# A change to a kernel

A Trainium2 kernel in Tile. Each change is traced through the code before it is run; then its result is given, and at the end why.

## The inputs

From the reference program:

~~~python
D_MODEL = 1024
BATCH = 1
SEQ = 256
DEPTH = 2
N_EVEN = (DEPTH + 1) // 2
N_ODD = DEPTH // 2
A_WIDTH = D_MODEL // 2
A_HEADS = 4
A_HEAD_DIM = A_WIDTH // A_HEADS
MLSTM_CHUNK = 128
CONV_WIDTH = 5
B_WIDTH = D_MODEL - A_WIDTH
B_GROUPS = 4
B_GROUP_DIM = B_WIDTH // B_GROUPS
SGU_CHUNK = 128
AB_IN = 4 * A_WIDTH + 4 * A_HEADS + 2 * B_WIDTH
C_HEADS = 16
C_NOPE = 64
C_ROPE = 32
C_V = 64
Q_LORA = 384
KV_LORA = 256
C_IN = Q_LORA + KV_LORA + C_ROPE
ROPE_BASE = 10000.0
Q_BLOCK = 128
D_FF = 4 * D_MODEL
EPS = 1e-6
DEPTH_2 = 1
N_HEADS = 16
HEAD_DIM = D_MODEL // N_HEADS
N_MIXERS = 2
CHUNK = 64
LEFT_CHUNKS = 8
BAND = (LEFT_CHUNKS + 1) * CHUNK
REL_CLIP = 128
N_REL = (CHUNK - 1) + REL_CLIP + 1
D_FF_2 = int(math.ceil(D_MODEL * 8 / 3 / 256) * 256)
N_A_LAYERS = (DEPTH_2 + N_MIXERS - 1) // N_MIXERS
RMS_EPS = 1e-6
_drawn_inputs = setup_inputs
def setup_inputs(seed=0):
    out = dict(first_inputs(seed))
    for name, value in second_inputs(seed + 1).items():
        if name != "x":
            out[name + "_2"] = value
    return out
def setup_inputs(seed=0):
    import zlib
    import numpy as np
    out = dict(_drawn_inputs(seed))
    spreads = {}
    factors = {'ab_norm': 2.903,
     'ab_head_g': 7.141,
     'ab_v_g': 7.022,
     'ab_bs': 7.614,
     'c_norm': 8.0,
     'c_q_g': 8.0,
     'c_kv_g': 8.0,
     'g_pre_mix_2': 3.263,
     'g_post_mix_2': 3.514,
     'g_pre_ffn_2': 3.67,
     'g_post_ffn_2': 4.847}
    for name, (base, spread) in spreads.items():
        noise = np.random.default_rng([zlib.crc32(name.encode()), seed]).standard_normal(out[name].shape)
        drawn = base * np.exp(spread * noise) if base else spread * noise
        out[name] = __import__('jax').numpy.asarray(drawn.astype(out[name].dtype))
    for name, factor in factors.items():
        out[name] = (out[name] * factor).astype(out[name].dtype)
    return out
~~~

## The kernel

This version passes the check below. Parts that the changes do not touch are left out, as marked.

~~~python
import math
from contextlib import ExitStack, nullcontext
import numpy as np
import concourse.bass as bass
import concourse.tile as tile
from concourse import mybir
from concourse._compat import with_exitstack
F32 = mybir.dt.float32
F32R = mybir.dt.float32r
BF16 = mybir.dt.bfloat16
I32 = mybir.dt.int32
AF = mybir.ActivationFunctionType
ALU = mybir.AluOpType
AX = mybir.AxisListType.X
P = 128
T = 256
D = 1024
KB = D // P
NH = 16
BLK = 16
DFF = 4096
DFF2 = 2816
EPS = 1e-6
# ... lines 24 to 30 stand in the diff
for _name, _w in (
    ("ab_norm", 8), ("c_norm", 8), ("ffn_norm0", 8), ("ffn_norm1", 8), ("final_norm", 8),
    ("g_pre_mix", 8), ("g_pre_ffn", 8),
    ("q_g", 3), ("kv_g", 2), ("conv", 40), ("head_g", 4), ("v_g", 4),
    ("freq", 1), ("sign", 1),
):
    _COLS[_name] = (_n, _w)
    _n += _w
NCOLS = _n
_TWO_PI = 2.0 * math.pi
def spread(ap, axis, n):
    shape = list(ap.shape)
    shape[axis] = n
    return ap.broadcast_to(shape)
def _parts(v, bits, n):
    out = []
    for _ in range(n):
# ... lines 48 to 50 left out
        out.append(p)
# ... lines 52 to 54 left out
PI_SAFE = float(np.nextafter(np.float32(math.pi), np.float32(0)))
ON_POOL = {"w_qk01": (1,), "w_qk23": (1,), "w_vb": (1,), "w_u": (1,), "w_oa": (1,), "w_ab_out": (1,),
           "w_cin": (2,), "w_uq": (1,), "w_uv": (0,), "w_c_out": (2, 3),
           "w1_1": (0, 1), "w_o2": (1, 2, 3)}
class Later:
    def __init__(self):
        self.now, self.q, self.n = 0.0, [], 0
    def __call__(self, dt, fn):
        self.n += 1
        self.q.append((self.now + dt, self.n, fn))
        self.q.sort(key=lambda e: e[:2])
    def tick(self, dt):
        self.now += dt
        while self.q and self.q[0][0] <= self.now:
            self.q.pop(0)[2]()
    def flush(self):
        while self.q:
            self.q.pop(0)[2]()
class Stream:
    RAW = 3
    BUFS = 4
    def __init__(self, tc, later, raw_pool, hl_pool, items, on_pool=()):
        nc = tc.nc
        self.tc, self.behind = tc, None
        self.on_pool = set(on_pool)
        self.nc, self.later, self.raw_pool, self.hl_pool, self.items = nc, later, raw_pool, hl_pool, items
        self.raw, self.hl, self.todo = {}, {}, {}
        self.n_dma = self.n_split = self.n_use = self.n_plan = 0
    def dma(self, parts=1, between=None):
# ... lines 84 to 89 left out
        for j in range(parts):
            s = slice(j * w // parts, (j + 1) * w // parts)
# ... lines 92 to 97 left out
    def split(self):
# ... lines 99 to 118 left out
        for n, s in enumerate(parts):
            steps.append(lambda s=s: h(s))
            steps.append(lambda s=s, last=n == len(parts) - 1: l(s, last))
        self.todo[i] = steps
    def step(self, i):
# ... lines 124 to 127 left out
        if self.todo[i]:
            self.todo[i].pop(0)()
# ... lines 130 to 133 left out
    def get(self):
        i = self.n_use
        self.n_plan = max(self.n_plan, i + 1)
        self.force(i)
        self.n_use += 1
        return self.hl.pop(i)
    def done(self, held=1, t=0.3):
        while self.n_plan < min(self.n_use + self.BUFS - held, len(self.items)):
            i = self.n_plan
            self.n_plan += 1
            for _ in range(2 * self.parts(i)):
                self.later(t, lambda i=i: self.step(i))
                t += 2.5 / self.parts(i)
@with_exitstack
def block_kernel(ctx, tc, a, out):
# ... lines 149 to 151 left out
    keep = ctx.enter_context(tc.tile_pool(name="keep", bufs=1))
    rawp = ctx.enter_context(tc.tile_pool(name="rawp", bufs=Stream.RAW))
    gap = ctx.enter_context(tc.tile_pool(name="gap", bufs=1))
    hlp = ctx.enter_context(tc.tile_pool(name="hlp", bufs=Stream.BUFS))
# ... lines 156 to 162 left out
    def mmt():
        return mm.tile([P, 512], F32, tag="mm", name="mm")
    def auxt():
        return aux.tile([P, 512], F32, tag="aux", name="aux")
    head = keep.tile([P, NCOLS + KB * T], F32, name="head")
    cols = head[:, 0:NCOLS]
    x = head[:, NCOLS:].rearrange("p (k t) -> p k t", k=KB)
    ident = keep.tile([P, P], F32, name="ident")
    ones = keep.tile([P, P], F32, name="ones")
    ones_r = keep.tile([P, P], F32R, name="ones_r")
    nhalf = keep.tile([P, 8], F32, name="nhalf")
    warm = keep.tile([P, 1], F32, name="warm")
    r_col = [keep.tile([P, 2], F32, name=f"r_col{i}") for i in range(2)]
    rbc = [keep.tile([P, T], F32, name=f"rbc{i}") for i in range(2)]
    s_acc = [keep.tile([P, T], F32, name=f"s_acc{i}") for i in range(2)]
    gfp = keep.tile([P, KB], F32, name="gfp")
    keep.tile([P, PAD_X], F32, name="pad_x")
# ... lines 180 to 192 stand in the diff
        if n == "w_cin":
            items[-1] = items[-1][:, 0:KB * P]
        on_pool += [first + i for i in ON_POOL.get(n, ())]
    later = Later()
    S = Stream(tc, later, rawp, hlp, items, on_pool)
    def load_x(k0, k1):
        c = slice(NCOLS + k0 * T if k0 else 0, NCOLS + k1 * T)
        nc.sync.dma_start(head[:, c], a["head"][:, c])
    parts = {0: (0, 1), 1: (1, 2), 2: (2, 4), 4: (4, 6), 6: (6, 8)}
    for i in range(2):
        S.dma(parts=4, between=lambda j, i=i: load_x(*parts[4 * i + j]) if 4 * i + j in parts else None)
    S.dma()
    dve.memset(ones, 1.0)
    pool.memset(nhalf, -0.5)
    pool.tensor_copy(ones_r, ones)
    ps = auxt()
    for _ in range(WARM_UP):
        pe.matmul(ps[:, 0:P], ones, ones, start=True, stop=True)
    act.activation(warm, ones[:, 0:1], AF.Exp)
    def sel(t, src, fill, base, cm, step, cmp):
        pool.affine_select(t, src, pattern=[[step, t.shape[-1]]], compare_op=cmp, fill=fill,
                           base=base, channel_multiplier=cm)
    sel(ident, ones, 0.0, 0, 1, -1, ALU.is_equal)
# ... lines 216 to 221 stand in the diff
    def per_k(t, n=KB):
        return [t[:, k] for k in range(n)]
    XH, XL = per_k(xh), per_k(xl)
    state = {}
    def split_x(k, src, scale):
        act.activation(xh[:, k], src, AF.Copy, scale=scale)
        dve.scalar_tensor_tensor(xl[:, k], src, scale, xh[:, k].bitcast(F32), op0=ALU.mult,
                                 op1=ALU.subtract)
    def split_lo(k, g):
        dve.scalar_tensor_tensor(xl[:, k], x[:, k], col(g, k), xh[:, k].bitcast(F32), op0=ALU.mult,
                                 op1=ALU.subtract)
    def stat(k, src, acc, last=KB - 1, scale=1.0):
        if k == 0:
            act.activation(acc, src, AF.Square, scale=scale)
        else:
            sq = tmp.tile([P, T], F32, tag="sq", name="sq", bufs=3)
            act.activation(sq, src, AF.Square, scale=scale)
            state["sum"] = (dve if k == last else pool).tensor_tensor(acc, acc, sq, op=ALU.add)
    def colsum(acc):
        ps = auxt()
        for tt in range(2):
            pe.matmul(ps[:, tt:tt + 1], acc[:, tt * P:(tt + 1) * P], ones[:, 0:1], start=True, stop=True)
        return ps[:, 0:2]
    def rsq(dst, ps, inv_n, eps=EPS):
        v = tmp.tile([P, 2], F32, tag="v2", name="v2")
        dve.tensor_scalar(v, ps, inv_n, eps, op0=ALU.mult, op1=ALU.add)
        pool.tensor_tensor(dst, v, nhalf[:, 0:2], op=ALU.pow)
    def diag(c2, scale=None):
        dg = tmp.tile([P, 2, 2, P], F32R, tag="dg", name="dg", bufs=2)
        for tt in range(2):
            c, h = c2[:, tt:tt + 1], dg[:, 0, tt]
            if scale is not None:
                cs = tmp.tile([P, 1], F32, tag="cs", name="cs")
                dve.tensor_scalar(cs, c, scale, None, op0=ALU.mult)
                c = cs
            dve.tensor_scalar(h, ident, c, None, op0=ALU.mult)
            dve.scalar_tensor_tensor(dg[:, 1, tt], ident, c, h.bitcast(F32), op0=ALU.mult, op1=ALU.subtract)
        return dg
    def spread_rows(dst, dg):
        ps = auxt()
        for i in range(2):
            pe.matmul(ps[:, 0:T], ones_r, dg[:, i].rearrange("p a b -> p (a b)"), start=i == 0, stop=i == 1)
        S.behind = act.activation(dst, ps[:, 0:T], AF.Copy)
    def bcast(dst, c2, scale=None, dt=0.0):
        dg = diag(c2, scale)
        if dt:
            later(dt, lambda: spread_rows(dst, dg))
        else:
            spread_rows(dst, dg)
    def thin(w, g):
        o = _COLS[g][0]
        ws = tmp.tile([P, T], F32, tag="rs", name="ws").rearrange("p (k c) -> p k c", k=KB)
        dve.tensor_tensor(ws, w, spread(cols[:, o:o + KB].unsqueeze(2), 2, 32), op=ALU.mult)
        ps = auxt()
# ... lines 276 to 279 left out
        later.tick(1.0)
        return ps[:, 0:T]
    def three(ps, wh, wl, h, l, start, stop):
        pe.matmul(ps, wh, h, start=start, stop=False)
        pe.matmul(ps, wh, l, start=False, stop=False)
        pe.matmul(ps, wl, h, start=False, stop=stop)
        later.tick(0.33)
    def tgemm(h, l, nk, nm, evac, group=2, bpc=BLK, lead=0, ks=None, pre=None, psums={}):
        m = 0
        if lead:
            nch = lead * nk // BLK
            chs = [S.get() for _ in range(nch)]
            pss = [None] * lead
            ks = ks or list(range(nk))
            for j, k in enumerate(ks):
                if pre and j in pre:
                    pre[j]()
                for i in range(lead):
                    if j == 0:
                        pss[i] = mmt()
                    c, b = divmod(i * nk + k, BLK)
                    wh, wl = chs[c]
                    s = slice(b * P, (b + 1) * P)
                    three(pss[i][:, 0:T], wh[:, s], wl[:, s], h[k], l[k], j == 0, j == nk - 1)
            for i in range(lead):
                evac(i, pss[i][:, 0:T].rearrange("p (a b) -> p a b", a=1))
            S.done()
            m = lead
        b = 0
        wh = wl = None
        while m < nm:
            g = min(group, nm - m)
            ps = psums.get(m, mmt)().rearrange("p (a b) -> p a b", a=2)
            for i in range(g):
                for k in range(nk):
                    if b == bpc:
                        S.done()
                        b = 0
                    if b == 0:
                        wh, wl = S.get()
                    s = slice(b * P, (b + 1) * P)
                    three(ps[:, i], wh[:, s], wl[:, s], h[k], l[k], k == 0, k == nk - 1)
                    b += 1
            evac(m, ps[:, 0:g])
            if b == bpc:
                S.done()
                b = 0
            m += g
        if b:
            S.done()
    def mgemm(h, l, nk, evac, per=4, apart=False, hook=None):
        pss = [mmt() for _ in range(2)]
        n = nk // per
        def part(tt, k, w):
            wh, wl = w
            s = slice(k % per * 512, (k % per + 1) * 512)
            ts = slice(tt * P, (tt + 1) * P)
# ... lines 337 to 360 left out
    def tgemm_tok(h, l, nk, evac, psum, hook=None):
        pss = [[psum() for _ in range(2)] for _ in range(2)]
        def part(tt, n, k, w):
            wh, wl = w
            ts, ns = slice(tt * P, (tt + 1) * P), slice((k % 2 * 2 + n) * 512, (k % 2 * 2 + n + 1) * 512)
# ... lines 366 to 383 left out
        S.done(held=2)
        for tt in range(2):
# ... lines 386 to 389 left out
    def residual(m, ps, acc, g):
        for i in range(ps.shape[1]):
            k = m + i
            dve.tensor_tensor(x[:, k], ps[:, i], x[:, k], op=ALU.add)
            stat(k, x[:, k], acc)
            split_x(k, x[:, k], col(g, k))
# ... lines 396 to 403 left out
    def ffn(acc_in, acc_out, g_next, extra=None, side=None):
        with tc.tile_pool(name="ffn", bufs=1) as fp:
# ... lines 406 to 426 left out
    with tc.tile_pool(name="ab", bufs=1) as ap:
# ... lines 428 to 504 left out
        def gates_scan():
# ... lines 506 to 508 left out
            for tt in range(2):
                ts = slice(tt * P, (tt + 1) * P)
# ... lines 511 to 516 left out
        def gates_tok():
            pm = auxt()
            for tt in range(2):
                ts = slice(tt * P, (tt + 1) * P)
# ... lines 521 to 539 left out
        def gates_E(hd):
# ... lines 541 to 545 left out
            for i in range(2):
                j = hd + i
                a0, a1 = a_t[:, 0, j:j + 1], a_t[:, 1, j:j + 1]
                if j < 4:
                    act.activation(E[:, j, 0:2], pm[:, i].rearrange("p (a b) -> p a b", a=2), AF.Exp, scale=-1.0,
                                   bias=a0)
                    act.activation(E[:, j, 2], pm[:, i, P:T], AF.Exp, scale=-1.0, bias=a1)
                else:
                    act.activation(E[:, j, 0], pm[:, i, 0:P], AF.Exp, scale=-1.0, bias=a0)
                    act.activation(E[:, j, 1:3], pm[:, i].rearrange("p (a b) -> p a b", a=2), AF.Exp, scale=-1.0,
                                   bias=a1)
# ... lines 557 to 584 left out
        with tc.tile_pool(name="mix", bufs=2) as mp:
# ... lines 586 to 596 left out
            def ml_scores(h):
# ... lines 598 to 601 left out
                sc = P ** -0.5
# ... lines 603 to 686 left out
            mctx = tc.manual_schedule(engines={mybir.EngineType.PE})
            mctx.__enter__()
            tgemm(XH, XL, KB, 4, qk_evac)
            tgemm(XH, XL, KB, 4, lambda m, ps: qk_evac(4 + m, ps))
# ... lines 691 to 696 left out
            mgemm(XH, XL, KB, vb_evac)
            mctx.__exit__(None, None, None)
# ... lines 699 to 701 left out
            tgemm(XH, XL, KB, 4, u_evac)
            yah = ap.tile([P, 2, 4, T], F32R, tag="E", name="yah")
            YH = per_k(yah[:, 0], 4) + per_k(ybh, 4)
            YL = per_k(yah[:, 1], 4) + per_k(ybl, 4)
# ... lines 706 to 710 left out
            tgemm(XH, XL, KB, 4, oa_evac)
            for h in range(2, 4):
                later((2.0, 2.7)[h - 2], lambda h=h: ha(h))
            tgemm(YH, YL, KB, 8, lambda m, ps: residual(m, ps, s_acc[1], "ffn_norm0"), lead=4,
                  ks=[4, 5, 6, 7, 0, 1, 2, 3])
        cpool.__exit__(None, None, None)
    def rope_tables(fp):
# ... lines 718 to 725 left out
        dve.tensor_scalar(nf, ang, 1.0 / _TWO_PI, MAGIC, op0=ALU.mult, op1=ALU.add)
        dve.tensor_scalar(nf, nf, MAGIC, None, op0=ALU.subtract)
        dve.tensor_scalar(nh, nf, 1.0 / 2048, MAGIC, op0=ALU.mult, op1=ALU.add)
        dve.tensor_scalar(nh, nh, MAGIC, 2048.0, op0=ALU.subtract, op1=ALU.mult)
        dve.tensor_tensor(nf, nf, nh, op=ALU.subtract)
        for c in PI_PARTS:
            for n_ in (nh, nf):
                dve.scalar_tensor_tensor(ang, n_, -c, ang, op0=ALU.mult, op1=ALU.add)
        dve.tensor_scalar(ang, ang, PI_SAFE, -PI_SAFE, op0=ALU.min, op1=ALU.max)
        act.activation(nf, ang, AF.Abs)
        dve.tensor_scalar(nf, nf, -1.0, math.pi / 2, op0=ALU.mult, op1=ALU.add)
        act.activation(sinT, ang, AF.Sin)
        act.activation(cosT, nf, AF.Sin)
        dve.tensor_scalar(sinT, sinT, col("sign", 0), None, op0=ALU.mult)
        act.activation(warm, cosT[:, 0:1], AF.Exp)
# ... lines 741 to 755 stand in the diff
        srq = ap.tile([P, 2], F32, name="srq")
        nsrq = ap.tile([P, 2], F32, name="nsrq")
        pst = {"kv": auxt(), "q": auxt()}
        wkr = mp.tile([P, KB, 32], F32, tag="wkr", name="wkr", bufs=1)
        act.dma_start(wkr, a["w_ckr"])
        def c_stat(key):
            for tt in range(2):
                pe.matmul(pst[key][:, tt:tt + 1], state[key][:, tt * P:(tt + 1) * P], ones[:, 0:1],
                          start=True, stop=True)
        def lat_rms(dst, key, n):
            c_stat(key)
            t = mp.tile([P, 2], F32, tag="lr", name="lr")
            dve.tensor_tensor(t, pst[key][:, 0:2], r2, op=ALU.mult)
            dve.tensor_scalar(t, t, 1.0 / n, EPS, op0=ALU.mult, op1=ALU.add)
            pool.tensor_tensor(t, t, nhalf[:, 0:2], op=ALU.pow)
            dve.tensor_tensor(dst, t, r_col[0], op=ALU.mult)
        def rq_chain():
            lat_rms(rq, "q", 384)
            pool.tensor_scalar(srq, rq, 96.0 ** -0.5, None, op0=ALU.mult)
# ... lines 775 to 799 stand in the diff
                    state[key] = sq
                else:
                    n = mp.tile([P, T], F32, tag="sqa", name="sqa", bufs=2)
# ... lines 803 to 925 stand in the diff
    def final_evac(m, ps, rb):
        for i in range(ps.shape[1]):
            k = m + i
            t = tmp.tile([P, T], F32, tag="rs", name="rs")
            dve.tensor_tensor(t, ps[:, i], rb, op=ALU.mult)
            dve.tensor_tensor(x[:, k], t, x[:, k], op=ALU.add)
            split_x(k, x[:, k], gfp[:, k:k + 1])
            stat(k, x[:, k], s_acc[0])
            stat(k, x[:, k], s_acc[1], scale=col("final_norm", k))
    ffn(s_acc[1], None, None, extra=final_evac)
    def post_norm(tt):
        v = tmp.tile([P, 1], F32, tag="v1", name="v1")
        dve.tensor_scalar(v, ss[:, tt, 0:1], ss[:, tt, 1:2], EPS, op0=ALU.add, op1=ALU.add)
        pool.tensor_tensor(r1[:, tt:tt + 1], v, nhalf[:, 0:1], op=ALU.pow)
    b2 = ctx.enter_context(tc.tile_pool(name="b2", bufs=1))
    xt = b2.tile([P, 2, D], F32, name="xt")
# ... lines 942 to 946 left out
    def row(i):
        t = b2.tile([P, D], F32, tag="row", name="row")
        act.dma_start(t, a["rows"][:, i].broadcast_to([P, D]))
        return t
    fin_row = row(0)
    def square(src, acc, scale):
        sq = tmp.tile([P, 512], BF16, tag="sq", name="junk", bufs=3)
        act.activation(sq, src, AF.Square, scale=scale, accum_out=acc)
    RD = D ** -0.5
    with tc.tile_pool(name="cra", bufs=1) as ap, tc.tile_pool(name="crt", bufs=2) as mp:
        LX = 383
        er = ap.tile([NH, LX + 192], F32, tag="v", name="er")
        ext, rel = er[:, 0:LX], er[:, LX:]
        B = ap.tile([P, NH, T], F32, name="B")
        act.dma_start(rel, a["rel_rev"])
        pool.tensor_copy(ext[:, 0:127], spread(rel[:, 0:1], 1, 127))
        pool.tensor_copy(ext[:, 127:319], rel)
        pool.tensor_copy(ext[:, 319:383], spread(rel[:, 191:192], 1, 64))
        dext = dram.tile([NH, LX], F32, name="dext")
        act.dma_start(dext, ext)
        for q in range(4):
            src = dext[:, 0:T]
            act.dma_start(B[32 * q:32 * q + 32], bass.AP(
                tensor=src.tensor, offset=src.offset + 127 - 32 * q - 31, ap=[[1, 32], [LX, NH], [1, T]]))
        qT = [ap.tile([P, T], F32, tag="q", name="qT", bufs=8) for _ in range(8)]
        kT = [ap.tile([P, T], F32, tag="k", name="kT", bufs=8) for _ in range(8)]
        v = ap.tile([P, 2, D], F32, tag="v", name="v")
        yh, yl = [None] * KB, [None] * KB
        R = ap.tile([P, 2], F32, name="R")
        def qk_chain():
            rf = r_col[0]
            c0, c1 = colsum(s_acc[0]), colsum(s_acc[1])
            rsq(rf, c0, 1.0 / D)
            t = mp.tile([P, 2], F32, tag="lr", name="lr")
            dve.tensor_tensor(t, rf, rf, op=ALU.mult)
            dve.tensor_tensor(t, t, c1, op=ALU.mult)
            rsq(R, t, 1.0 / D)
            dve.tensor_tensor(R, R, rf, op=ALU.mult)
            bcast(rbc[1], R, scale=0.125, dt=3.3)
            bcast(rbc[0], R, dt=4.3)
        def x_tok(tt, b):
            ps = auxt()
# ... lines 989 to 1009 left out
        tgemm(XH, XL, KB, 16, qk_out, lead=4, psums={4: auxt})
        st_p, st_t = {}, {}
        QS = (slice(0, P), slice(P, 3 * P))
        KS = (slice(0, P), slice(0, T))
        HALF = (slice(0, 64), slice(64, P))
        def sc(j):
            pss = [auxt(), auxt()]
            for qt in range(2):
                for i, rr in enumerate(HALF):
                    pe.matmul(pss[i][:, QS[qt]], qT[j][rr, qt * P:(qt + 1) * P], kT[j][rr, KS[qt]],
                              start=True, stop=True)
            later.tick(0.65)
            mx = mp.tile([P, 4], F32, tag="mx", name="mx", bufs=3)
            nm = mp.tile([P, 4], F32, tag="nm", name="nm", bufs=3)
            sm = mp.tile([P, 4], F32, tag="sm", name="sm", bufs=5)
            prs = []
            for i in range(2):
                pr = mp.tile([P, 3 * P], F32, tag="pr", name="pr", bufs=10)
                prs.append(pr)
                for qt in range(2):
                    c = 2 * i + qt
                    dve.tensor_tensor_reduce(pr[:, QS[qt]], pss[i][:, QS[qt]], B[:, 2 * j + i, P * (1 - qt):T],
                                             op0=ALU.add, op1=ALU.max, scale=1.0, scalar=-3.0e38,
                                             accum_out=mx[:, c:c + 1])
            dve.tensor_scalar(nm, mx, -1.0, None, op0=ALU.mult)
            for i in range(2):
                for qt in range(2):
                    c = 2 * i + qt
                    S.behind = act.activation(prs[i][:, QS[qt]], prs[i][:, QS[qt]], AF.Exp, bias=nm[:, c:c + 1],
                                              accum_out=sm[:, c:c + 1])
            st_p[j] = (prs, sm)
        def nrm(j):
            prs, sm = st_p[j]
            dve.reciprocal(sm, sm)
            for i in range(2):
                for qt in range(2):
                    c = 2 * i + qt
                    (pool if i else dve).tensor_scalar(prs[i][:, QS[qt]], prs[i][:, QS[qt]], sm[:, c:c + 1], None,
                                                       op0=ALU.mult)
        def tr(j):
            prs, sm = st_p.pop(j)
            st_t[j] = []
            for i in range(2):
                ps = auxt()
                for n in range(3):
                    pe.transpose(ps[:, n * P:(n + 1) * P], prs[i][:, n * P:(n + 1) * P], ident)
                pT = mp.tile([P, 3 * P], F32, tag="pT", name="pT", bufs=4)
                (act.activation(pT, ps[:, 0:3 * P], AF.Copy) if i else dve.tensor_copy(pT, ps[:, 0:3 * P]))
                st_t[j].append(pT)
            later.tick(0.65)
        def pv(j):
            pTs = st_t.pop(j)
            o = auxt()
            for kt in range(2):
                for i, rr in enumerate(HALF):
                    pe.matmul(o[rr, kt * P:T], v[:, kt, (2 * j + i) * 64:(2 * j + i + 1) * 64],
                              pTs[i][:, T * kt:T + P * kt], start=kt == 0, stop=kt == 1)
            later.tick(0.65)
            yh[j] = ap.tile([P, T], F32R, tag="q", name="yh", bufs=8)
            yl[j] = ap.tile([P, T], F32R, tag="k", name="yl", bufs=8)
            S.behind = act.activation(yh[j], o[:, 0:T], AF.Copy)
            dve.tensor_tensor(yl[j], o[:, 0:T], yh[j].bitcast(F32), op=ALU.subtract)
        def attend(s):
            for j in range(NH // 2):
                if s == 2 * j + 9:
                    pv(j)
            for j in range(NH // 2):
                if s == 2 * j + 7:
                    tr(j)
            for j in range(NH // 2):
                if s == 2 * j + 2:
                    nrm(j)
                if s == 2 * j:
                    sc(j)
        def v_evac(n):
            return lambda tt, ps: act.activation(v[:, tt, n * 512:(n + 1) * 512], ps, AF.Copy, scale=R[:, tt:tt + 1])
        mctx = tc.manual_schedule(engines={mybir.EngineType.PE})
        mctx.__enter__()
        mgemm(XH, XL, KB, v_evac(0), hook=attend)
        mgemm(XH, XL, KB, v_evac(1), hook=lambda k: attend(8 + k))
# ... lines 1090 to 1105 left out
        def x_feat(tt, b):
            ps = auxt()
            ts = slice(tt * P, (tt + 1) * P)
# ... lines 1109 to 1120 left out
        tgemm_tok(yh, yl, KB, wo_evac, mmt, hook=lambda s: attend(16 + s))
    with tc.tile_pool(name="swi", bufs=1) as ap, tc.tile_pool(name="swt", bufs=2) as mp:
# ... lines 1123 to 1140 left out
        def gu_feat(tt):
            ps = auxt()
            ts = slice(tt * P, (tt + 1) * P)
# ... lines 1144 to 1155 left out
        mgemm(XH, XL, KB, gate_tok, apart=True)
        mctx.__exit__(None, None, None)
        mgemm(XH, XL, KB, up_tok, apart=True)
        tgemm(XH, XL, KB, 2 * NF - 8, lambda m, ps: gu_out(4 + m // 2, ps[:, 0], ps[:, 1]))
        ffn_row = row(2)
        def down_evac(tt, n, ps):
            ns = slice(n * 512, (n + 1) * 512)
# ... lines 1163 to 1167 left out
            if n:
                for b in range(2):
                    bs = slice(b * 512, (b + 1) * 512)
                    y = ap.tile([P, 512], F32, tag="y", name="y", bufs=4)
                    dve.scalar_tensor_tensor(y, mg[:, tt, bs], r1[:, tt:tt + 1], xt[:, tt, bs],
                                             op0=ALU.mult, op1=ALU.add)
                    (nc.sync if b else act).dma_start(out[:, tt, bs], y)
        tgemm_tok(per_k(hh, NF), per_k(hl, NF), NF, down_evac, auxt)
def _blocks(w, bpc=BLK):
    k, m = w.shape
    b = w.reshape(k // P, P, m // P, P).transpose(2, 0, 1, 3).reshape(-1, P, P)
    n = b.shape[0] // bpc
    return np.ascontiguousarray(b.reshape(n, bpc, P, P).transpose(0, 2, 1, 3).reshape(n, P, bpc * P))
def _rows(w, per=4):
    k, m = w.shape
    b = w.reshape(k // P // per, per, P, m // 512, 512).transpose(3, 0, 2, 1, 4)
    return np.ascontiguousarray(b.reshape(-1, P, per * 512))
def _full(w):
    k, m = w.shape
    return np.ascontiguousarray(w.reshape(k // P // 2, 2, P, m).transpose(0, 2, 1, 3).reshape(-1, P, 2 * m))
def _flat(w):
    k, m = w.shape
    return np.ascontiguousarray(w.reshape(k // P, P, m).transpose(1, 0, 2).reshape(P, -1))
def _thin(w):
    o = np.zeros((P, KB, 32), w.dtype)
    o[:, :, :w.shape[1]] = w.reshape(KB, P, -1).transpose(1, 0, 2)
    return o
def _col(v):
    return v.reshape(-1, P).T
def _layout(i):
    f = np.float32
    i = {k: np.asarray(v) for k, v in i.items()}
    o = {}
    xt = i["x"][0].T.reshape(KB, P, T).transpose(1, 0, 2)
    o["pos"] = np.ascontiguousarray(i["positions"].astype(np.int32).reshape(1, T))
# ... lines 1203 to 1205 left out
    qkp = np.concatenate([np.r_[512 + h * P:512 + h * P + P, h * P:h * P + P] for h in range(4)])
    o["w_qk01"] = _blocks(w[:, :1024][:, qkp[:512]])
    o["w_qk23"] = _blocks(w[:, :1024][:, qkp[512:]])
    o["w_va"] = _rows(w[:, 1024:1536])
    o["w_oa"] = _blocks(w[:, 1536:2048])
    o["w_u"] = _blocks(w[:, 2064:2576])
    o["w_vb"] = _rows(w[:, 2576:3088])
    o["w_ab_out"] = _blocks(i["ab_w_out"][0])
    o["gate_b"] = np.ascontiguousarray(i["ab_gate_b"][0][gperm].reshape(1, 16))
    o["bs"] = np.ascontiguousarray(i["ab_bs"][0].reshape(1, 4, P))
    o["wsT"] = np.ascontiguousarray(i["ab_ws"][0].transpose(2, 0, 1))
    for l in range(2):
        o[f"w1_{l}"] = _blocks(i["ffn_w1"][l])
        o[f"w2_{l}"] = _blocks(i["ffn_w2"][l])
    w = i["c_w_in"][0]
    cin = np.concatenate([w[:, 384:640], w[:, 0:384]], axis=1)
    b = cin.reshape(KB, P, 5, P).transpose(2, 0, 1, 3).reshape(-1, P, P)
    b = np.concatenate([b, np.zeros((8, P, P), f)])
# ... lines 1224 to 1234 stand in the diff
    o["w_o2"] = _full(i["w_o_2"][0])
    gu = np.stack([i["w_gate_2"][0].reshape(D, -1, P), i["w_up_2"][0].reshape(D, -1, P)], axis=2)
    o["w_gu4"] = np.concatenate([_rows(i["w_gate_2"][0][:, :512]), _rows(i["w_up_2"][0][:, :512])])
    o["w_gu"] = _blocks(gu[:, 4:].reshape(D, 2 * DFF2 - 1024))
    o["w_down"] = _full(i["w_down_2"][0])
    o["rows"] = np.ascontiguousarray(np.stack([i["final_norm"], i["g_post_mix_2"][0], i["g_post_ffn_2"][0]])[None])
    o["rel_rev"] = np.ascontiguousarray(i["rel_bias_2"][0][:, ::-1])
    freq = (f(10000.0) ** (-np.arange(16, dtype=f) / f(16))).astype(f)
    sign = np.r_[-np.ones(16, f), np.ones(16, f)]
    parts = {
        "ab_norm": _col(i["ab_norm"][0]), "c_norm": _col(i["c_norm"][0]),
        "ffn_norm0": _col(i["ffn_norm"][0]), "ffn_norm1": _col(i["ffn_norm"][1]),
        "final_norm": _col(i["final_norm"]), "g_pre_mix": _col(i["g_pre_mix_2"][0]),
        "g_pre_ffn": _col(i["g_pre_ffn_2"][0]), "q_g": _col(i["c_q_g"][0]), "kv_g": _col(i["c_kv_g"][0]),
        "conv": i["ab_conv"][0][:, qkp].reshape(40, P).T, "head_g": _col(i["ab_head_g"][0]),
        "v_g": _col(i["ab_v_g"][0]), "freq": np.tile(freq, 8)[:, None], "sign": np.tile(sign, 4)[:, None],
    }
    o["head"] = np.ascontiguousarray(np.concatenate([parts[n] for n in _COLS] + [xt.reshape(P, -1)], axis=1).astype(f))
    return o
def _build(nc, arrays):
# ... lines 1255 to 1257 left out
    out = nc.dram_tensor("out_0_dram", (P, 2, D), F32, kind="ExternalOutput").ap()
    with tile.TileContext(nc, schedule_with_timeline_sim=True) as tc:
        block_kernel(tc, args, out)
def kernel(**inputs):
# ... lines 1262 to 1268 left out
    return np.ascontiguousarray(y.transpose(1, 0, 2)).reshape(1, T, D)
~~~

## The check

Each version is built for the chip and then run in the instruction-level simulator with its race detector on. The run must end, and the outputs must be finite and agree with the reference within bounds. A version can fail by a data race, a semaphore race, a deadlock, NaN or inf, wrong values, a read of memory that it has not written, or a refusal by the build. The simulator fills memory that was never written with NaN and refuses most reads of bytes that still belong to an earlier tile. Tile gives a tile its slot at its first write; tiles of one tag take their slots in the order in which the code first writes them, while other ready work may be reordered; a deadlock over slots is found when the kernel is built. The race detector takes semaphore waits and drains, with what follows from them, as order. Queue order serves between TensorE's matmuls and transposes, except in the row-tile case below; on another engine it does not order a compute instruction's write after an earlier compute instruction's read, whatever the distance. It also counts as data races, when nothing orders them, two engines on one PSUM bank and 32-partition quadrant, reads included; two matmuls from different row tiles of one tiling mode into one bank and quadrant; and two Pool instructions in which different Q7 cores both read or both write the same 16 partitions, the cores being counted from each operand's start partition. A wait on an engine's compute instruction covers its earlier compute instructions. Most reads of SBUF or PSUM bytes last written under another tensor's name are refused, padding included.

## Change 1, to the kernel above

~~~diff
--- before.py
+++ after.py
@@ -24,7 +24,7 @@
 BIG = 1.0e30
 AHEAD = 300
 PAD_X = 1216 // 4
-PAD_W = 4800 // 4
+PAD_W = 4800 // 4 - P
 WARM_UP = 8
 _COLS = {}
 _n = 0
@@ -180,13 +180,14 @@
     xh = keep.tile([P, KB, T], F32R, name="xh")
     xl = keep.tile([P, KB, T], F32R, name="xl")
     fold = gap.tile([P, 32], F32, name="fold")
+    fold4 = gap.tile([P, P], F32, name="fold4")
     cosT = gap.tile([P, T], F32, name="cosT")
     sinT = gap.tile([P, T], F32, name="sinT")
     gap.tile([P, PAD_W], F32, name="pad_w")
     items = []
     on_pool = []
     for n in ("w_va", "w_qk01", "w_qk23", "w_vb", "w_u", "w_oa", "w_ab_out", "w1_0", "w2_0", "w_cin",
-              "w_uq", "w_uk", "w_uv", "w_c_out", "w1_1", "w2_1", "w_qk2", "w_v2",
+              "w_uq", "w_uk", "w_uv", "w_uq2", "w_c_out", "w1_1", "w2_1", "w_qk2", "w_v2",
               "w_o2", "w_gu4", "w_gu", "w_down"):
         first = len(items)
         items += [a[n][i] for i in range(a[n].shape[0])]
@@ -216,6 +217,8 @@
     pool.tensor_tensor(fold, ident[:, 0:32], ident[:, 32:64], op=ALU.add)
     for i in range(2, 4):
         pool.tensor_tensor(fold, fold, ident[:, 32 * i:32 * i + 32], op=ALU.add)
+    for i in range(4):
+        pool.tensor_copy(fold4[:, 32 * i:32 * i + 32], fold)
     def col(name, j):
         o = _COLS[name][0] + j
         return cols[:, o:o + 1]
@@ -741,15 +744,16 @@
     ffn(s_acc[1], s_acc[0], "c_norm", side=(30.0, rope_tables))
     with tc.tile_pool(name="mla", bufs=1) as ap:
         mpc = tc.tile_pool(name="mlt", bufs=2)
-        mp = mpc.__enter__()
-        ckv = mp.tile([P, 2, T], F32, tag="ckv", name="ckv", bufs=1)
         ch = ap.tile([P, 5, T], F32R, name="ch")
         cl = ap.tile([P, 5, T], F32R, name="cl")
-        qT = ap.tile([96, NH, T], F32, name="qT")
-        kT = ap.tile([96, NH, T], F32, name="kT")
+        qn = [ap.tile([P, 2, T], F32, tag="q", name="qn", bufs=4) for _ in range(4)]
+        kn = [ap.tile([P, 2, T], F32, tag="k", name="kn", bufs=4) for _ in range(4)]
+        qr = ap.tile([P, 4, T], F32, name="qr")
+        kr = ap.tile([P, T], F32, name="kr")
         v = ap.tile([P, 2, D], F32, name="v")
-        yh = ap.tile([P, KB, T], F32R, name="yh")
-        yl = ap.tile([P, KB, T], F32R, name="yl")
+        yh, yl = [None] * KB, [None] * KB
+        pT_ = [ap.tile([P, 2, T], F32, name=f"pT{i}") for i in range(3)]
+        mp = mpc.__enter__()
         r2 = ap.tile([P, 2], F32, name="r2")
         rq = ap.tile([P, 2], F32, name="rq")
         rkv = ap.tile([P, 2], F32, name="rkv")
@@ -775,25 +779,16 @@
             pool.tensor_scalar(nsrq, rq, -(96.0 ** -0.5), None, op0=ALU.mult)
         def rkv_chain():
             lat_rms(rkv, "kv", 256)
-            bcast(rbc[1], rkv, dt=2.0)
-            later(2.1, kv_split)
-        def kv_split():
-            for j in range(2):
-                dve.tensor_tensor(ckv[:, j], ckv[:, j], rbc[1], op=ALU.mult)
-                act.activation(ch[:, j], ckv[:, j], AF.Copy)
-                dve.tensor_tensor(cl[:, j], ckv[:, j], ch[:, j].bitcast(F32), op=ALU.subtract)
+            bcast(rbc[1], rkv, dt=4.0)
         def c_evac(m, ps):
             for i in range(ps.shape[1]):
                 j = m + i
                 kv = j < 2
                 g = col("kv_g", j) if kv else col("q_g", j - 2)
                 sq = tmp.tile([P, T], F32, tag="sq", name="sq", bufs=3)
-                if kv:
-                    act.activation(ckv[:, j], ps[:, i], AF.Copy, scale=g)
-                else:
-                    act.activation(ch[:, j], ps[:, i], AF.Copy, scale=g)
-                    dve.scalar_tensor_tensor(cl[:, j], ps[:, i], g, ch[:, j].bitcast(F32), op0=ALU.mult,
-                                             op1=ALU.subtract)
+                act.activation(ch[:, j], ps[:, i], AF.Copy, scale=g)
+                dve.scalar_tensor_tensor(cl[:, j], ps[:, i], g, ch[:, j].bitcast(F32), op0=ALU.mult,
+                                         op1=ALU.subtract)
                 act.activation(sq, ps[:, i], AF.Square)
                 key = "kv" if kv else "q"
                 if j in (0, 2):
@@ -803,123 +798,197 @@
                     pool.tensor_tensor(n, state[key], sq, op=ALU.add)
                     state[key] = n
                 if j == 1:
-                    later(2.0, rkv_chain)
+                    later(3.7, rkv_chain)
                 if j == 4:
-                    later(3.5, rq_chain)
+                    later(6.0, rq_chain)
         def c_chain():
             rsq(r_col[0], colsum(s_acc[0]), 1.0 / D)
             dve.tensor_tensor(r2, r_col[0], r_col[0], op=ALU.mult)
             bcast(rbc[0], r_col[0], dt=2.5)
         later(3.3, c_chain)
         tgemm(XH, XL, KB, 5, c_evac, lead=4, psums={4: auxt})
+        SHUF = [(i + 16) % 32 for i in range(32)]
         kr4 = tmp.tile([P, T], F32, tag="rs", name="kr4")
+        mctx = tc.manual_schedule(engines={mybir.EngineType.PE})
+        mctx.__enter__()
         act.activation(kr4, thin(wkr, "c_norm"), AF.Copy)
-        pk = auxt()
-        pe.matmul(pk[0:32, 0:T], fold, kr4, start=True, stop=True)
-        SHUF = [(i + 16) % 32 for i in range(32)]
-        kr = mp.tile([32, T], F32, tag="kr", name="kr", bufs=1)
-        dve.tensor_tensor(kr, pk[0:32, 0:T], rbc[0][0:32], op=ALU.mult)
-        k2 = mp.tile([32, T], F32, tag="k2", name="k2", bufs=1)
-        dve.stream_shuffle(k2, kr, SHUF)
-        pool.tensor_tensor(kr, kr, cosT[0:32], op=ALU.mult)
-        dve.tensor_tensor(k2, k2, sinT[0:32], op=ALU.mult)
-        dve.tensor_tensor(kr, kr, k2, op=ALU.add)
-        nc.sync.dma_start(kT[64:96], spread(kr.unsqueeze(1), 1, NH))
-        def uq_evac(m, ps):
-            if m < 4:
-                for i in range(2):
-                    qs = mp.tile([P, T], F32, tag="qs", name="qs")
-                    q2 = mp.tile([P, T], F32, tag="q2", name="q2")
-                    act.activation(qs, ps[:, i], AF.Copy)
-                    dve.stream_shuffle(q2, qs, SHUF)
-                    pool.tensor_tensor(qs, qs, cosT, op=ALU.mult)
-                    dve.tensor_tensor(q2, q2, sinT, op=ALU.mult)
-                    for j in range(4):
-                        rr = slice(32 * j, 32 * j + 32)
-                        (dve if j < 2 else pool).tensor_tensor(qT[64:96, 4 * (m + i) + j], qs[rr], q2[rr], op=ALU.add)
-            else:
-                h = 2 * (m - 4)
-                q4 = qT[0:64, h:h + 4].rearrange("p (a b) t -> p a b t", b=2)
-                act.activation(q4[:, :, 0], ps[0:64], AF.Copy)
-                act.activation(q4[:, :, 1], ps[64:128], AF.Copy)
-        tgemm(per_k(ch, 5)[2:5], per_k(cl, 5)[2:5], 3, 12, uq_evac, bpc=12)
-        def uk_evac(m, ps):
-            h = 2 * m
-            k4 = kT[0:64, h:h + 4].rearrange("p (a b) t -> p a b t", b=2)
-            act.activation(k4[:, :, 0], ps[0:64], AF.Copy)
-            dve.tensor_copy(k4[:, :, 1], ps[64:128])
-        tgemm(per_k(ch, 5)[0:2], per_k(cl, 5)[0:2], 2, 8, uk_evac)
+        def key_rope():
+            pk = auxt()
+            pe.matmul(pk[:, 0:T], fold4, kr4, start=True, stop=True)
+            k2 = mp.tile([P, T], F32, tag="k2", name="k2", bufs=1)
+            dve.tensor_tensor(kr, pk[:, 0:T], rbc[0], op=ALU.mult)
+            dve.stream_shuffle(k2, kr, SHUF)
+            pool.tensor_tensor(kr, kr, cosT, op=ALU.mult)
+            dve.tensor_tensor(k2, k2, sinT, op=ALU.mult)
+            dve.tensor_tensor(kr, kr, k2, op=ALU.add)
+        def tiles(w, b0, h, l, nk, n):
+            ps = mmt().rearrange("p (a b) -> p a b", a=2)
+            wh, wl = w
+            for i in range(n):
+                for k in range(nk):
+                    s = slice((b0 + i * nk + k) * P, (b0 + i * nk + k + 1) * P)
+                    three(ps[:, i], wh[:, s], wl[:, s], h[k], l[k], k == 0, k == nk - 1)
+            return ps
+        CK, CL = per_k(ch, 5), per_k(cl, 5)
+        def q_rope(w, g):
+            ps = tiles(w, 6 * g, CK[2:5], CL[2:5], 3, 2)
+            qs = qr[:, 2 * g:2 * g + 2]
+            q2 = mp.tile([P, 2, T], F32, tag="q2", name="q2")
+            act.activation(qs, ps, AF.Copy)
+            for i in range(2):
+                dve.stream_shuffle(q2[:, i], qs[:, i], SHUF)
+                pool.tensor_tensor(qs[:, i], qs[:, i], cosT, op=ALU.mult)
+                dve.tensor_tensor(q2[:, i], q2[:, i], sinT, op=ALU.mult)
+                dve.tensor_tensor(qs[:, i], qs[:, i], q2[:, i], op=ALU.add)
+        def q_nope(w, g):
+            S.behind = act.activation(qn[g], tiles(w, 6 * (g % 2), CK[2:5], CL[2:5], 3, 2), AF.Copy)
+        def k_nope(w, g):
+            ps = tiles(w, 4 * g, CK[0:2], CL[0:2], 2, 2)
+            for i in range(2):
+                dve.tensor_tensor(kn[g][:, i], ps[:, i], rbc[1], op=ALU.mult)
+        def values(w, n, tt):
+            ts = slice(tt * P, (tt + 1) * P)
+            ps = mmt()
+            wh, wl = w
+            for k in range(2):
+                s = slice(k * D + n * 512, k * D + n * 512 + 512)
+                pe.matmul(ps, ch[:, k, ts], wh[:, s], start=k == 0, stop=False)
+                pe.matmul(ps, ch[:, k, ts], wl[:, s], start=False, stop=False)
+                pe.matmul(ps, cl[:, k, ts], wh[:, s], start=False, stop=k == 1)
+            later.tick(1.3)
+            act.activation(v[:, tt, n * 512:(n + 1) * 512], ps, AF.Copy, scale=rkv[:, tt:tt + 1])
+        w = S.get()
+        q_rope(w, 0)
+        key_rope()
+        q_rope(w, 1)
+        S.done()
+        w = S.get()
+        q_nope(w, 0)
+        q_nope(w, 1)
+        S.done()
+        wk = S.get()
+        k_nope(wk, 0)
+        k_nope(wk, 1)
         later.flush()
         mpc.__exit__(None, None, None)
         mpc = tc.tile_pool(name="mls", bufs=2)
         mp = mpc.__enter__()
         st_p, st_t = {}, {}
-        def sc(h):
-            ps = mmt().rearrange("p (a b) -> p a b", a=2)
+        HALF = (slice(0, 64), slice(64, P))
+        def sc(a):
+            pss = [auxt().rearrange("p (a b) -> p a b", a=2) for _ in range(4)]
+            for p in range(2):
+                for qt in range(2):
+                    for i, rr in enumerate(HALF):
+                        pe.matmul(pss[2 * p + i][:, qt], qn[a][rr, p, qt * P:(qt + 1) * P], kn[a][rr, p],
+                                  start=qt == 0, stop=False)
             for qt in range(2):
-                pe.matmul(ps[:, qt], qT[:, h, qt * P:(qt + 1) * P], kT[:, h], start=True, stop=True)
-            mx = mp.tile([P, 2], F32, tag="mx", name="mx", bufs=3)
-            sm = mp.tile([P, 2], F32, tag="sm", name="sm", bufs=4)
-            pr = mp.tile([P, 2, T], F32, tag="pr", name="pr", bufs=4)
-            dve.tensor_reduce(mx, ps, axis=AX, op=ALU.max)
-            dve.tensor_tensor(mx, mx, nsrq, op=ALU.mult)
-            for qt in range(2):
-                S.behind = act.activation(pr[:, qt], ps[:, qt], AF.Exp, scale=srq[:, qt:qt + 1],
-                                          bias=mx[:, qt:qt + 1], accum_out=sm[:, qt:qt + 1])
-            st_p[h] = (pr, sm)
-        def nrm(h):
-            pr, sm = st_p[h]
+                for i in range(4):
+                    rr = slice(32 * i, 32 * i + 32)
+                    pe.matmul(pss[i][:, qt], qr[rr, a, qt * P:(qt + 1) * P], kr[rr], start=False, stop=qt == 1)
+            later.tick(2.6)
+            for p in range(2):
+                mx = mp.tile([P, 2, 2], F32, tag="mx", name="mx", bufs=3)
+                sm = mp.tile([P, 2, 2], F32, tag="sm", name="sm", bufs=8)
+                prs = [mp.tile([P, 2, T], F32, tag="pr", name="pr", bufs=16) for _ in range(2)]
+                for i in range(2):
+                    dve.tensor_reduce(mx[:, i], pss[2 * p + i], axis=AX, op=ALU.max)
+                dve.tensor_tensor(mx, mx, spread(nsrq.unsqueeze(1), 1, 2), op=ALU.mult)
+                for i in range(2):
+                    for qt in range(2):
+                        S.behind = act.activation(prs[i][:, qt], pss[2 * p + i][:, qt], AF.Exp,
+                                                  scale=srq[:, qt:qt + 1], bias=mx[:, i, qt:qt + 1],
+                                                  accum_out=sm[:, i, qt:qt + 1])
+                st_p[2 * a + p] = (prs, sm)
+        def nrm(j):
+            prs, sm = st_p[j]
             dve.reciprocal(sm, sm)
-            for qt in range(2):
-                dve.tensor_scalar(pr[:, qt], pr[:, qt], sm[:, qt:qt + 1], None, op0=ALU.mult)
-        def tr(h):
-            pr, sm = st_p.pop(h)
-            ps = auxt().rearrange("p (a b) -> p a b", a=2)
+            for i in range(2):
+                for qt in range(2):
+                    (pool if i else dve).tensor_scalar(prs[i][:, qt], prs[i][:, qt], sm[:, i, qt:qt + 1], None,
+                                                       op0=ALU.mult)
+        def tr(j):
+            prs, sm = st_p.pop(j)
+            st_t[j] = []
+            for i in range(2):
+                ps = auxt().rearrange("p (a b) -> p a b", a=2)
+                for kt in range(2):
+                    for qt in range(2):
+                        pe.transpose(ps[:, kt, qt * P:(qt + 1) * P], prs[i][:, qt, kt * P:(kt + 1) * P], ident)
+                pT = pT_[(2 * j + i) % 3]
+                (act.activation(pT, ps, AF.Copy) if i else dve.tensor_copy(pT, ps))
+                st_t[j].append(pT)
+            later.tick(0.9)
+        def pv(j):
+            pTs = st_t.pop(j)
+            o = auxt()
             for kt in range(2):
-                for qt in range(2):
-                    pe.transpose(ps[:, kt, qt * P:(qt + 1) * P], pr[:, qt, kt * P:(kt + 1) * P], ident)
-            pT = mp.tile([P, 2, T], F32, tag="pT", name="pT", bufs=2)
-            (act.activation(pT, ps, AF.Copy) if h % 2 else dve.tensor_copy(pT, ps))
-            st_t[h] = pT
-        def pv(h):
-            pT = st_t.pop(h)
-            if h % 2 == 0:
-                state["o"] = auxt()
-            o = state["o"]
-            rr = slice(64 * (h % 2), 64 * (h % 2) + 64)
-            for kt in range(2):
-                pe.matmul(o[rr, 0:T], v[:, kt, h * 64:(h + 1) * 64], pT[:, kt], start=kt == 0, stop=kt == 1)
-            if h % 2:
-                j = h // 2
-                act.activation(yh[:, j], o[:, 0:T], AF.Copy)
-                dve.tensor_tensor(yl[:, j], o[:, 0:T], yh[:, j].bitcast(F32), op=ALU.subtract)
-        def attend(i):
-            if 0 <= i - 3 < NH:
-                tr(i - 3)
-            if 0 <= i - 4 < NH:
-                pv(i - 4)
-            if 0 <= i - 1 < NH:
-                nrm(i - 1)
-            if i < NH:
-                sc(i)
-        wh, wl = S.get()
-        for n in range(2):
-            for tt in range(2):
-                ts = slice(tt * P, (tt + 1) * P)
-                ps = auxt()
-                for k in range(2):
-                    s = slice(k * D + n * 512, k * D + n * 512 + 512)
-                    pe.matmul(ps, ch[:, k, ts], wh[:, s], start=k == 0, stop=False)
-                    pe.matmul(ps, ch[:, k, ts], wl[:, s], start=False, stop=False)
-                    pe.matmul(ps, cl[:, k, ts], wh[:, s], start=False, stop=k == 1)
-                act.activation(v[:, tt, n * 512:(n + 1) * 512], ps, AF.Copy)
-                if n + tt:
-                    attend(n + n * tt + (1 - n) * (tt - 1))
+                for i, rr in enumerate(HALF):
+                    pe.matmul(o[rr, 0:T], v[:, kt, (2 * j + i) * 64:(2 * j + i + 1) * 64], pTs[i][:, kt],
+                              start=kt == 0, stop=kt == 1)
+            later.tick(0.9)
+            if j % 2 == 0:
+                state["yh"] = ap.tile([P, 2, T], F32R, tag="q", name="yh", bufs=4)
+                state["yl"] = ap.tile([P, 2, T], F32R, tag="k", name="yl", bufs=4)
+            yh[j], yl[j] = state["yh"][:, j % 2], state["yl"][:, j % 2]
+            S.behind = act.activation(yh[j], o[:, 0:T], AF.Copy)
+            dve.tensor_tensor(yl[j], o[:, 0:T], yh[j].bitcast(F32), op=ALU.subtract)
+        sc(0)
+        wv = S.get()
+        values(wv, 0, 0)
+        nrm(0)
+        nrm(1)
+        sc(1)
+        values(wv, 0, 1)
+        w = S.get()
+        nrm(2)
+        nrm(3)
+        q_nope(w, 2)
+        k_nope(wk, 2)
+        k_nope(wk, 3)
+        S.done(held=3)
+        sc(2)
+        values(wv, 1, 0)
+        q_nope(w, 3)
+        S.done(held=2)
+        nrm(4)
+        nrm(5)
+        sc(3)
+        tr(0)
+        values(wv, 1, 1)
         S.done()
-        for i in range(3, NH):
-            attend(i)
-        tgemm(per_k(yh), per_k(yl), KB, 8, lambda m, ps: residual(m, ps, s_acc[1], "ffn_norm1"), lead=4,
-              pre={0: lambda: attend(16), 1: lambda: attend(17), 3: lambda: attend(18), 5: lambda: attend(19)})
+        nrm(6)
+        nrm(7)
+        pv(0)
+        tr(1)
+        pss = [mmt().rearrange("p (a b) -> p a b", a=2) for _ in range(4)]
+        def c_out(w, m, k):
+            wh, wl = w
+            s = slice((k % 2 * KB + m) * P, (k % 2 * KB + m + 1) * P)
+            three(pss[m // 2][:, m % 2], wh[:, s], wl[:, s], yh[k], yl[k], k == 0 and m % 2 == 0,
+                  k == KB - 1 and m % 2 == 1)
+        for k in range(6):
+            if k % 2 == 0:
+                w = S.get()
+            for n in range(2):
+                if n:
+                    (tr(k + 2) if k + 2 < 8 else None)
+                else:
+                    pv(k + 1)
+                for m in range(4 * n, 4 * n + 4):
+                    c_out(w, m, k)
+            if k % 2:
+                S.done()
+        w = S.get()
+        for g in range(4):
+            if g == 0:
+                pv(7)
+            for m in (2 * g, 2 * g + 1):
+                for k in (6, 7):
+                    c_out(w, m, k)
+            residual(2 * g, pss[g], s_acc[1], "ffn_norm1")
+        S.done()
+        mctx.__exit__(None, None, None)
         mpc.__exit__(None, None, None)
     o1, o2 = _COLS["final_norm"][0], _COLS["g_pre_mix"][0]
     dve.tensor_tensor(gfp, cols[:, o1:o1 + 8], cols[:, o2:o2 + 8], op=ALU.mult)
@@ -1224,11 +1293,12 @@
     o["w_cin"] = np.ascontiguousarray(b.reshape(3, BLK, P, P).transpose(0, 2, 1, 3).reshape(3, P, BLK * P))
     o["w_ckr"] = _thin(w[:, 640:672])
     w = i["c_w_uq"][0].reshape(384, NH, 96)
-    o["w_uq"] = _blocks(np.concatenate([w[:, :, 64:].reshape(384, 512), w[:, :, :64].reshape(384, 1024)], axis=1), 12)
+    uq = _blocks(np.concatenate([w[:, :, 64:].reshape(384, 512), w[:, :, :64].reshape(384, 1024)], axis=1), 12)
+    o["w_uq"], o["w_uq2"] = np.ascontiguousarray(uq[:2]), np.ascontiguousarray(uq[2:])
     w = i["c_w_ukv"][0].reshape(256, NH, 128)
     o["w_uk"] = _blocks(w[:, :, :64].reshape(256, 1024))
     o["w_uv"] = _flat(w[:, :, 64:].reshape(256, 1024))[None]
-    o["w_c_out"] = _blocks(i["c_w_out"][0])
+    o["w_c_out"] = _full(i["c_w_out"][0])
     w = i["w_qkv_2"][0]
     o["w_qk2"] = _blocks(w[:, :2048])
     o["w_v2"] = _rows(w[:, 2048:])
~~~

### Trace

**1. Hunks in order.**
- `PAD_W` loses P floats (512 B). `fold4` [P,128] F32 (512 B) joins `gap`.
- The items list gets `w_uq2` after `w_uv`.
- Pool fills `fold4` with four copies of `fold`.
- The `mla` pool replaces `qT`/`kT` and whole `yh`/`yl` by `qn`/`kn` (tags `q`/`k`, 4 slots), `qr`, `kr` and three `pT_`. `mlt` opens later and `ckv` goes.
- `c_evac` treats kv like q. `rkv` now scales at `k_nope` and `values`. Delays become 3.7, 4.0 and 6.0.
- The projections, attention and output product are rewritten under PE manual order. Scores take four aux banks, and the output product takes four mm banks.
- The layout splits `w_uq` 2+1, and `w_c_out` becomes `_full`.

**2. Space.** `gap` is neutral: +512 −512 B. Main tiles of `mla` before: 10+16+16+8+8+8 = 66 KiB, plus `mls` pr 8 and pT 4, giving 78 KiB. After: ch/cl 10, qn 8, kn 8, qr 4, kr 1, v 8, pT_ 6 = 45 KiB, plus pr 16×2 = 32, giving 77 KiB. The small mx/sm tiles grow by about 128 B. The peak falls, so there is no refusal here.

**3. Layout against items.** `uq` has (512+1024)/128 = 12 column tiles × 3 = 36 blocks, so 3 chunks of 12. Chunk 0 is rope tiles 0..3, which `q_rope(w, g)` reads at blocks `6 * g`. Chunk 1 is nope tiles 0..3, and chunk 2 (`w_uq2`) is tiles 4..7, read at `6 * (g % 2)`. `w_uk` is 16 blocks, one chunk; `k_nope` reads `4 * g`, the last trip ending at block 15. `_full` of c_out gives 4 chunks of 2048 columns, and `(k % 2 * KB + m) * P` selects row half and column block. Get order uq0, uq1, uk, uv, uq2, c0..c3 equals list order.

**4. Stream slots.** Number uq0 as 0. After uq0, `done` plans up to item 3; after uq1, n_use = 2, up to 4, and item 4 reuses slot 0, finished. Gets of uk, uv, uq2 bring n_use to 5. `S.done(held=3)` plans item 5 on item 1's slot. `held=2`, after `q_nope(w, 3)`, plans item 6 on uk's slot; `k_nope(wk, 3)` came earlier. The next `done`, after `values(wv, 1, 1)`, plans item 7 on uv's slot. c0's `done` plans item 8 on uq2's. No planned slot is one still to be read, so manual PE order meets no slot cycle.

**5. Is `rbc[1]` written before `k_nope` reads it?** Take evac(1) as time 0. `rkv_chain` is due at 3.7. Tile m=4 ticks 8×0.33 = 2.64, and `thin` ticks 1.0, to 3.64. The first `three` in `q_rope(w,0)` reaches 3.97, so the chain runs and `spread_rows` is due at 7.97. `q_rope` 0 and 1 end at 7.60; the second `three` of `q_nope(w,0)` reaches 8.26 and issues the spread. `k_nope(wk,0)` starts after about 11.5. `rq_chain`, due at 8.64, runs at about 8.92, before `sc(0)`. `c_chain` (3.3) and its spread (about 5.8) fall inside the lead loop of about 10.6, so `rbc[0]` and `r2` are ready. The closures use `mp` while it is `mlt`; `later.flush()` precedes its exit.

**6. Score flags.** In `sc`, bank `pss[2p+i]` gets `start=qt == 0`: the first matmul clears bits over the bank in all four quadrants (M = 128). For qt=1, start is False on columns 256..511 whose bits are clear, so it overwrites, as the Trainium skill's PSUM page states for a matmul without the first flag. The rope matmuls then add on set bits in both halves. All reads follow the last rope matmul of the tile.

**7. Row tiles.** Within the nope loops a bank has one row tile: 64·i for `pss[2p+i]`. Within rope, bank i has only tile 32·i, both qt. Does the pair nope/rope clash? Bank 1 sees rows 64..127, then rows 32..63; bank 2 sees 0..63, then 64..95. These are different row tiles but of different tiling modes (64 rows, then 32); the check's conflict names tiles of one mode. The general clause "except across row tiles" leaves a residue of doubt. Start partition 96 is a listed row position on the skill's TensorE page.

**8. Head mapping.** `qr[:, a]` rows 32i are head 4a+i; bank 2p+i is head 4a+2p+i; `qn[a][rr, p]` is tile 2a+p, half i: the same head. `kr` is replicated in all four groups, because `fold4[k, 32j+c]` is 1 where k mod 32 = c. `fold4` is filled at the start by Pool, all operands from partition 0, so no cores cross.

**9. kv scaling.** ch+cl is now g·raw. `k_nope` multiplies columns (tokens) by `rbc[1]`; `values` scales token partitions by `rkv[:, tt:tt + 1]`. Each applies the norm once. `kr` uses `rbc[0]` once. `mx` [P,i,qt] times `nsrq` broadcast over i matches `bias=mx[:, i, qt:qt + 1]`.

**10. Slots in attention.** pr: 4 per `sc`, 16 in all, with 16 slots; sm: 8 of 8. `sc(1)` needs all four aux banks; each is freed by exps of `sc(0)` that depend only on earlier PE work. Tag `q`: qn0..3 are all written before `sc(3)`; the first `yh` write is `pv(0)` after it, taking qn0's slot, whose last reader was `sc(0)`. Tag `k` likewise.

**11. tr/pv loop.** tr(0) writes pT_0,1 and pv(0) reads them; tr(1) writes 2,0, after pv(0). k=0: pv(1) reads 2,0, then tr(2) writes 1,2. k=3: pv(4), then tr(5) writes 1,2. k=5: pv(6), then tr(7) writes 2,0; then pv(7). `yh[k]` is written before `c_out` k each time: pv(0) before the loop, pv(k+1) in trip k, pv(7) before the tail. `pv` writes halves of o as column tiles in separate quadrants, so its start flags do not clear each other.

**12. Output flags.** `k == 0 and m % 2 == 0` clears each bank once; m odd overwrites clear columns; k = 1..7 add. At the tail m=2g, 2g+1 take k=6,7, stop comes at the odd m, then `residual(2g, pss[g])` reads a finished bank. The mm banks held are 4, and the lead=4 product of the earlier code needs as many. tr and pv use aux only.

**13. Operands.** `k_nope`, `key_rope` and `yl` each have one PSUM input. Pool touches only SBUF. DVE pairs start at partition 0 together.

**14. Weighing.** No certain fault appears. The riskiest access is the rope matmul adding into a bank that another row tile of the 64-row mode wrote; it closes on `rr = slice(32 * i, 32 * i + 32)` paired with `pss[i]`, one tile per bank within each mode. A race there is the remaining alternative, with a build refusal at partition 96 behind it. The forecast is a pass.

Verdict before the run: it passes the check (chance of passing: 77 in 100).

### Result

The version passed the check.

## Why change 1 passed

A near version read memory that it had not written, or went out of bounds:

~~~text
RuntimeError: Attempt to read data for sbuf tensor whi_3964 (id: 402) accessed memory that's potentially conflicting with
  - whi_3390 (line 105, id: 335)
~~~

From that version to this one:

~~~diff
--- before.py
+++ after.py
@@ -188,5 +188,5 @@
     on_pool = []
     for n in ("w_va", "w_qk01", "w_qk23", "w_vb", "w_u", "w_oa", "w_ab_out", "w1_0", "w2_0", "w_cin",
-              "w_uq", "w_uk", "w_uq2", "w_uv", "w_c_out", "w1_1", "w2_1", "w_qk2", "w_v2",
+              "w_uq", "w_uk", "w_uv", "w_uq2", "w_c_out", "w1_1", "w2_1", "w_qk2", "w_v2",
               "w_o2", "w_gu4", "w_gu", "w_down"):
         first = len(items)
~~~

The place most easily broken is the pairing of list order with get order. `Stream.get` takes items by count alone, so `wv = S.get()` followed by `w = S.get()` for `q_nope(w, 2)` needs `"w_uk", "w_uv", "w_uq2"`.

The near version lists `w_uq2` before `w_uv`; nothing else differs. There `wv` receives `uq[2:]`, a chunk of 12 blocks, 1536 columns. `values` slices `k * D + n * 512`, so with k=1, n=0 it ends at 1536 and is inside. With n=1 it reads columns 1536 to 2048, which that chunk never wrote.

The message says `whi_3964` touched bytes of the earlier `whi_3390`, which fits a high-half slot wider than its new contents. The pair is likely `values(wv, 1, 0)` on an older full-width chunk: four items before `wv`'s is the last `w_cin`, cut to 1024 columns, so an earlier one still owns the tail. The tile allocation is left out.

Had the read been allowed, the nope queries of `w_uq2` would have been computed from value weights (not run). The deciding rule, most reads of bytes last written under another name are refused, comes from the check and the message.

The trace in hindsight. Step 3 decided it: "Get order uq0, uq1, uk, uv, uq2, c0..c3 equals list order" is the very line that the near version breaks. It did not go on to the width, 1536 columns against 2048, which makes a swap a refused read.

The slot counts of step 4, the times of step 5 (7.97, 8.26, 8.92), the sums of 78 and 77 KiB and the `pT_` rotation recount correctly.

The result settles step 7's doubt for the checker: `qr`/`kr` matmuls adding into banks that 64-row tiles wrote are accepted, start partition 96 included. It settles nothing for the chip. The final step ranked that doubt above the get order. Step 4 rests partly on the left-out `split` and `force`.

To carry over. When a change adds or splits an entry of a weight list that is consumed by count, match every `get` in program order to its list entry, and compare each consumer's largest column index with that chunk's width.
